# A change to a kernel

A Trainium2 kernel in Tile. Each change is traced through the code before it is run; then its result is given, and at the end why.

## The inputs

From the reference program:

~~~python
D_MODEL = 1024
BATCH = 1
SEQ = 512
DEPTH = 2
HEAD_DIM = 64
NSA_HEADS = 8
NSA_KV_GROUPS = 2
NSA_HPG = NSA_HEADS // NSA_KV_GROUPS
CMP_LEN = 32
CMP_STRIDE = 16
CMP_HIDDEN = 256
SEL_BLOCK = 64
SEL_TOPK = 16
WINDOW = 512
NSA_QBLOCK = 64
FORCE_BONUS = 1e4
GLA_HEADS = 4
GLA_DK = 32
GLA_DV = 64
GLA_RANK = 16
GLA_TAU = 16.0
GLA_CHUNK = 64
SG_GROUPS = 4
SG_CH = 64
SG_CHUNK = 128
NSA_W = NSA_HEADS * HEAD_DIM
GLA_W = GLA_HEADS * GLA_DV
SG_W = SG_GROUPS * SG_CH
D_MIX = NSA_W + GLA_W + SG_W
KV_W = NSA_KV_GROUPS * HEAD_DIM
IN_SIZES = (NSA_W, KV_W, KV_W, KV_W, KV_W, KV_W, KV_W, NSA_HEADS * 3,
            GLA_HEADS * GLA_DK, GLA_HEADS * GLA_DK, GLA_W, GLA_RANK, GLA_W, 2 * SG_W)
D_IN = sum(IN_SIZES)
D_FF = -(-8 * D_MODEL // (3 * 256)) * 256
ROPE_THETA = 10000.0
NORM_EPS = 1e-6
kernel_name = "hybrid_nsa_gla_gmlp_trunk"
_drawn_inputs = setup_inputs
def setup_inputs(seed: int = 0) -> dict:
    key = jax.random.key(seed)
    ks = jax.random.split(key, 32)
    L = DEPTH
    res = (2.0 * DEPTH) ** -0.5
    def nrm(k, shape, scale):
        return jax.random.normal(k, shape, jnp.float32) * scale
    def gain(k, shape):
        return 1.0 + nrm(k, shape, 0.02)
    return {
        "x": nrm(ks[0], (BATCH, SEQ, D_MODEL), 1.0),
        "attn_norm": gain(ks[1], (L, D_MODEL)),
        "w_in": nrm(ks[2], (L, D_MODEL, D_IN), D_MODEL ** -0.5),
        "cmp_pos_k": nrm(ks[3], (L, CMP_LEN, HEAD_DIM), 0.1),
        "cmp_w1_k": nrm(ks[4], (L, CMP_LEN * HEAD_DIM, CMP_HIDDEN), (CMP_LEN * HEAD_DIM) ** -0.5),
        "cmp_w2_k": nrm(ks[5], (L, CMP_HIDDEN, HEAD_DIM), CMP_HIDDEN ** -0.5),
        "cmp_pos_v": nrm(ks[6], (L, CMP_LEN, HEAD_DIM), 0.1),
        "cmp_w1_v": nrm(ks[7], (L, CMP_LEN * HEAD_DIM, CMP_HIDDEN), (CMP_LEN * HEAD_DIM) ** -0.5),
        "cmp_w2_v": nrm(ks[8], (L, CMP_HIDDEN, HEAD_DIM), CMP_HIDDEN ** -0.5),
        "gla_w_up": nrm(ks[9], (L, GLA_RANK, GLA_HEADS * GLA_DK), GLA_RANK ** -0.5),
        "gla_b_up": nrm(ks[10], (L, GLA_HEADS * GLA_DK), 0.1),
        "gla_norm": gain(ks[11], (L, GLA_DV)),
        "sg_ln_g": gain(ks[12], (L, SG_W)),
        "sg_ln_b": nrm(ks[13], (L, SG_W), 0.02),
        "sg_w": nrm(ks[14], (L, SG_GROUPS, SG_CHUNK, SG_CHUNK), SG_CHUNK ** -0.5),
        "sg_b": 1.0 + nrm(ks[15], (L, SG_GROUPS, SG_CHUNK), 0.1),
        "w_out": nrm(ks[16], (L, D_MIX, D_MODEL), D_MIX ** -0.5 * res),
        "ffn_norm": gain(ks[17], (L, D_MODEL)),
        "w_gate": nrm(ks[18], (L, D_MODEL, D_FF), D_MODEL ** -0.5),
        "w_up": nrm(ks[19], (L, D_MODEL, D_FF), D_MODEL ** -0.5),
        "w_down": nrm(ks[20], (L, D_FF, D_MODEL), D_FF ** -0.5 * res),
        "final_norm": gain(ks[21], (D_MODEL,)),
    }
def setup_inputs(seed=0):
    import zlib
    import numpy as np
    out = dict(_drawn_inputs(seed))
    spreads = {}
    factors = {'attn_norm': 4.717,
     'cmp_pos_k': 8.0,
     'cmp_pos_v': 12.782,
     'gla_b_up': 5.962,
     'gla_norm': 8.0,
     'sg_ln_g': 8.0,
     'sg_ln_b': 8.0,
     'ffn_norm': 4.949,
     'final_norm': 7.546}
    for name, (base, spread) in spreads.items():
        noise = np.random.default_rng([zlib.crc32(name.encode()), seed]).standard_normal(out[name].shape)
        drawn = base * np.exp(spread * noise) if base else spread * noise
        out[name] = __import__('jax').numpy.asarray(drawn.astype(out[name].dtype))
    for name, factor in factors.items():
        out[name] = (out[name] * factor).astype(out[name].dtype)
    return out
~~~

## The kernel

This version passes the check below. Parts that the changes do not touch are left out, as marked.

~~~python
import math
from contextlib import ExitStack
import numpy as np
import concourse.bass as bass
import concourse.tile as tile
from concourse import mybir
from concourse._compat import with_exitstack
F32 = mybir.dt.float32
F32R = mybir.dt.float32r
BF16 = mybir.dt.bfloat16
I32 = mybir.dt.int32
U8 = mybir.dt.uint8
AF = mybir.ActivationFunctionType
ALU = mybir.AluOpType
AX = mybir.AxisListType
P = 128
SEQ = 512
D = 1024
L = 2
KT = D // P
NT = SEQ // P
DFF = 2816
NF = DFF // P
H = 8
G = 2
HD = 64
NC_ = 31
GH = 4
DK = 32
DV = 64
EPS = 1e-6
NEG = -1e30
WPRI = 400
WU = (5, 2, 1)
EPRI = 600
EP = {}
JS = 3
XPOOL = (1,)
WPOOL = {}
WSITE = {}
XKP = ()
SORD = (3, 2, 1, 0)
TT = "tttt"
ATAGS = "gggggggg"
OT = "o"
P0B = (3, 3, 2, 2)
PREP = {(0, 0): (("q", 0), ("q", 1)), (0, 1): (("c", 0),), (0, 3): (("d", 0),), (1, 0): (("q", 2),), (2, 0): (("q", 3),), (2, 3): (("c", 1),),
        (4, 0): (("d", 1),)}
NBOTH = 2
ISP = (3, 1, 0)
ISA = (2,)
PBK = {"g": 2, "s": 3, "t": 2, "o": 1}
JG = ((0,), (1,), (2, 3))
BTAGS = "ggsssgto"
# ... lines 55 to 60 stand in the diff
def shape_constants():
    half = HD // 2
    inv = (1.0 / (np.float32(10000.0) ** (np.arange(half, dtype=np.float32) / np.float32(half)))).astype(np.float32)
    def rope_tab(pos):
        ang = (pos.astype(np.float32)[:, None] * inv[None, :]).astype(np.float32).astype(np.float64)
        c, s = np.cos(ang), np.sin(ang)
        return np.concatenate([c, c, -s, s], axis=1).astype(np.float32)
    tok = rope_tab(np.arange(SEQ)).reshape(NT, P, 2, HD).transpose(1, 2, 0, 3)
    rope = np.ascontiguousarray(tok).reshape(P, 2 * NT * HD)
    cend = np.arange(NC_) * 16 + 31
    ct = rope_tab(np.concatenate([cend, cend]))
    ropec = np.zeros((P, 2 * HD), np.float32)
    ropec[: 2 * NC_] = ct
    j = np.arange(P)
    i = np.arange(P)
    tsel = np.zeros((P, 9, P), np.float32)
    lmask = np.zeros((P, 7, 64), np.float32)
    for l, s in enumerate(LEVELS):
        for t in range(P):
            b = t // (2 * s) * (2 * s)
            m = b + s
            if t >= m:
                tsel[m : t + 1, l, t] = 1
            else:
                tsel[t + 1 : m, l, t] = 1
        up = np.array([b * 2 * s + s + r for b in range(P // (2 * s)) for r in range(s)])
        ub = up // (2 * s)
        lmask[:, l, :] = ((j[:, None] // (2 * s) == ub[None, :]) & (j[:, None] % (2 * s) < s)).astype(np.float32)
    tsel[:, 7, :] = j[:, None] > i[None, :]
    tsel[:, 8, :] = j[:, None] <= i[None, :]
    eye8 = np.eye(P, dtype=np.float32)
    masks8 = np.concatenate([lmask.reshape(P, 448), eye8], axis=1)
    t = np.arange(SEQ).reshape(NT, P)
    cm = np.zeros((P, NT, 32), np.float32)
    for n in range(NT):
        bad = (np.concatenate([cend, [10 ** 6]])[None, :] > t[n][:, None])
        cm[:, n, :] = np.where(bad, NEG, 0.0)
    mb = np.concatenate([np.eye(P), cm.reshape(P, -1)], axis=1).astype(np.float32)
    hones = np.zeros((P, GH), np.float32)
    for h in range(GH):
        hones[h * DK : (h + 1) * DK, h] = 1
    triu = (j[:, None] <= i[None, :]).astype(np.float32)
    fold = np.zeros((2, 64, 2 * NC_), np.float32)
    r31 = np.arange(NC_)
    fold[0, 0, :] = 1
    fold[0, 1 + r31, r31] = 1
    fold[0, 33 + r31, NC_ + r31] = 1
    fold[1, r31, r31] = 1
    fold[1, 32 + r31, NC_ + r31] = 1
    fold[1, 63, :] = 1
    fold = np.repeat(fold, 2, axis=1).transpose(1, 0, 2)
    cf = np.concatenate([rope, ropec, triu, hones,
                         np.ones((P, 1), np.float32), fold.reshape(P, -1)], axis=1).astype(np.float32)
    r64 = np.arange(64)
    am = np.zeros((64, SEQ), np.float32)
    am[:] = np.tile(np.where(i[None, :] < 2 * r64[:, None], MHI, np.where(i[None, :] == 2 * r64[:, None], 1.0, 0.0)), (1, NT))
    bb = np.zeros((64, P), np.float32)
    bb[r64, 2 * r64] = -MBIG / MHI
    bb[r64, 2 * r64 + 1] = -MBIG
    bm = np.zeros((64, 7, P), np.float32)
    for c in MDIAG:
        bm[:, c, :] = bb
    return {"am": am, "bm": bm.reshape(64, 7 * P), "eye": np.eye(P, dtype=np.float32), "cf": cf, "tsel": tsel.reshape(P, -1), "cm": np.concatenate([masks8, mb], axis=1).astype(np.float32)}
class K:
    pass
@with_exitstack
def trunk_kernel(ctx: ExitStack, tc: tile.TileContext, a, out):
    nc = tc.nc
    sq_d = 1.0 / D
    cp = ctx.enter_context(tc.tile_pool(name="cp", bufs=1))
    wp = ctx.enter_context(tc.tile_pool(name="wp", bufs=1))
    kp = ctx.enter_context(tc.tile_pool(name="kp", bufs=1))
    sm = ctx.enter_context(tc.tile_pool(name="sm", bufs=1))
    pp = ctx.enter_context(tc.tile_pool(name="pp", bufs=1, space=bass.MemoryType.PSUM))
    uid = [0]
    def nm(s):
        uid[0] += 1
        return f"{s}_{uid[0]}"
    PB = PBK
    banks = pp.tile([P, 8, 512], F32, name="banks")
# ... lines 141 to 145 left out
    def small(n, tag, bufs=4, dt=F32):
        return sm.tile([P, n], dt, tag=tag, name=nm(tag), bufs=bufs)
    sm.tile([P, 32], F32, name="pad_sm")
    ident = cp.tile([P, P], F32, name="ident")
# ... lines 150 to 173 left out
        cmr = wp.tile([P, 1024], F32, tag="raw", name="cmr", bufs=3)
# ... lines 175 to 188 left out
    q.dma_start(ident, a["eye"])
# ... lines 190 to 195 left out
    gtr = nc.tensor.transpose(gps0[:, 0:16], ga_raw, ident[0:16, 0:16])
# ... lines 197 to 200 left out
    def load_vectors():
# ... lines 202 to 209 left out
        nc.tensor.transpose(vps[:, 0:P], raw0[:, 0:P], ident)
# ... lines 211 to 221 left out
    xT = cp.tile([P, KT, SEQ], F32, name="xT")
# ... lines 223 to 247 left out
    def kt_tile():
        return kp.tile([P, 2, 2, SEQ], F32R, tag="kt", name=nm("kt"), bufs=6)
# ... lines 250 to 262 left out
            raw = wp.tile([P, 1024], F32, tag="raw", name=nm("raw"), bufs=3)
        loads(raw)
        return w_split(n, raw, pri, hl)
    def w_split(n, raw, pri=WPRI, hl=None):
        if hl is None:
            hl = wp.tile([P, 2, 1024], F32R, tag="hl", name=nm("hl"), bufs=4)
# ... lines 269 to 278 left out
        hl = w_unit(nk * w, loads, pri, raw, hl)
# ... lines 280 to 286 left out
    class Norm:
        def __init__(self):
            self.acc = sm.tile([P, SEQ], F32, tag="nacc", name=nm("nacc"), bufs=1)
            self.n = 0
        def add(self, src):
            if self.n == 0:
                nc.scalar.activation(self.acc, src, AF.Square)
            else:
                s = sm.tile([P, SEQ], F32, tag="nsq", name=nm("nsq"), bufs=1)
# ... lines 296 to 307 left out
        def broadcast(self):
            ps = psum("t")
            for t in range(NT):
                nc.tensor.transpose(ps[:, t * P : (t + 1) * P], self.r[:, t : t + 1].to_broadcast([P, P]), ident)
            rb = sm.tile([P, SEQ], F32, tag="rb", name=nm("rb"), bufs=1)
# ... lines 313 to 325 left out
    with tc.tile_pool(name="x0", bufs=1, reuse_waits="tile") as xp:
# ... lines 327 to 339 left out
        first = x_pair(0, 0, 256)
        er = []
        def e_load(q, k0):
            raw = xp.tile([P, D], F32, name=nm("er"))
            er.append((k0, 2, raw))
# ... lines 345 to 348 left out
        held = e_load(nc.sync, 2)
        tc.add_manual_dep(held.ins, first.ins.name, mybir.DependencyInfo(mybir.DependencyClass.Sync, mybir.DependencyReason.DATA),
                          reason="first loads alone")
        with tc.issue_after(held.ins):
# ... lines 353 to 358 left out
        def turn(n, m0, tag):
            ps = psum(tag)
            for m in range(2):
                for t in range(2):
                    nc.tensor.transpose(ps[:, (2 * m + t) * P : (2 * m + t + 1) * P], xs_[n][:, t, (m0 + m) * P : (m0 + m + 1) * P], ident)
            tk = slice(2 * n * P, (2 * n + 2) * P)
            hls = [[xkt[m0 // 2][:, m, s_, tk] for s_ in range(2)] for m in range(2)]
# ... lines 366 to 371 left out
            def keep():
                (nc.vector.tensor_copy if n else nc.scalar.copy)(xT[:, m0 : m0 + 2, tk], ps.rearrange("p (m t) -> p m t", m=2))
            return keep
        def weights(n):
            k0, nk, raw = er[n]
            hl = wp.tile([P, 2, 1024], F32R, tag="hl", name=nm("hl"), bufs=4)
# ... lines 378 to 381 left out
            eu.append((hl.rearrange("p s (k c) -> p s k c", k=2), k0, nk))
            return last
        pw = [psum("g") for _ in range(2)]
        with tc.issue_after(gtr.ins):
            keeps = [turn(0, 0, "s")]
        with tc.issue_after(his[0].ins):
            last = weights(0)
        for n in range(4):
            for p, q in ((0, 0), (1, 0), (0, 1)):
                for kk in range(2):
                    for t in range(2):
                        ins = nc.tensor.matmul(pw[t], xkt[n][:, kk, p, t * P : t * P + P], eu[n][0][:, q, kk, :],
                                               start=n == 0 and p + q + kk == 0, stop=n == 3 and q == 1 and kk == 1)
                with tc.issue_after(ins.ins):
                    if p + q == 0:
                        if n < 3:
                            keeps.append(turn(0, 2 * n + 2, "sst"[n]))
                            last = weights(n + 1)
                        else:
                            with tc.issue_after(los[0].ins):
                                sumsq(0)
                                sumsq(1)
                            keeps.append(turn(1, 0, "s"))
                    elif n == 3:
                        keeps.append(turn(1, 2 if p else 4, "os"[q]))
                        with tc.issue_after(his[0].ins):
# ... lines 408 to 410 left out
        with tc.issue_after(ins.ins):
            keeps.append(turn(1, 6, "s"))
# ... lines 413 to 424 left out
    class Ops:
        def __init__(self, gcols, kts, fp):
# ... lines 427 to 429 left out
            self.t = {5: kt_tile(), 6: kt_tile(), 7: fp.tile([P, 2, 2, SEQ], F32R, name=nm("op7"))}
        def at(self, i, kt, s_):
            if i in self.t:
                c = kt % 2 * 256
                return self.t[i][:, kt // 2, s_, c : c + 256]
            c = 256 if i in (3, 4) else 0
            return self.kts[(2 if i in (2, 4) else 0) + kt // 2][:, kt % 2, s_, c : c + 256]
        def need(self, i):
# ... lines 438 to 441 left out
            for kt in range(4):
# ... lines 443 to 446 left out
                a_, s_ = self.a[:, kt, :], self.s[:, kt, :]
                if i == 5:
                    nc.scalar.activation(a_, x21, AF.Copy, scale=g0)
                    stt(s_, x22, g1, a_, op0=ALU.mult, op1=ALU.subtract)
                    split_psum(hi, lo, s_)
                elif i == 6:
                    stt(s_, x11, g0, s_, op0=ALU.mult, op1=ALU.add)
                    turned(hi, lo, s_)
# ... lines 455 to 457 left out
                elif i == 0:
                    stt(s_, x12, g1, s_, op0=ALU.mult, op1=ALU.subtract)
                else:
                    turned(hi, lo, s_)
    def o_transposed(src, kt):
        for kk in range(2):
            ps = psum("t")
            for t in range(NT):
                nc.tensor.transpose(ps[:, t * P : (t + 1) * P], src[:, t, kk * P : (kk + 1) * P], ident)
            split_psum(kt[:, kk, 0, :], kt[:, kk, 1, :], ps)
    def mixer(l, norm, xkt, eu=None):
# ... lines 469 to 515 left out
        def units(c0, w, nks):
            us, k0 = [], 0
            for nk in nks:
                us.append((w_rows(w_in, k0 * P, nk, c0, w), k0, nk))
                k0 += nk
            return us
        with tc.tile_pool(name=f"mx{l}", bufs=1, reuse_waits="tile") as mp:
            def tmp(n=SEQ, dt=F32):
                return mp.tile([P, SEQ], dt, tag="tmp", name=nm("tmp"), bufs=6)[:, 0:n]
# ... lines 525 to 533 left out
            with tc.tile_pool(name=f"ma{l}", bufs=1, reuse_waits="tile") as ap:
                uv = ap.tile([P, NT, SEQ], F32, name=nm("uv"))
# ... lines 536 to 550 left out
                for g in range(4):
                    nc.tensor.transpose(wps[:, g * P : (g + 1) * P], wraw[:, g * P : (g + 1) * P], ident)
# ... lines 553 to 611 left out
                    raw = wp.tile([P, 1024], F32, tag="raw", name=nm("raw"), bufs=3)
# ... lines 613 to 626 left out
                def compressed(w_i):
# ... lines 628 to 642 left out
                    if w_i == 0:
# ... lines 644 to 655 left out
                        nc.tensor.transpose(kps[:, 0:62], kcd[0:62].rearrange("p a d -> p (a d)"), ident[0:62, 0:62])
# ... lines 657 to 697 left out
                def c1_units():
                    us, k0 = [], 0
                    for nk in (3, 3, 2):
# ... lines 701 to 706 left out
                        us.append((hl[:, :, 0 : nk * 296].rearrange("p s (k c) -> p s k c", k=nk), k0, nk))
# ... lines 708 to 711 left out
                def turn_ga(t):
                    nc.tensor.transpose(gps[0:17, t * P : (t + 1) * P], gas[t], ident)
# ... lines 714 to 734 left out
                ghl = [mp.tile([P, SEQ], F32R, tag="qr", name=nm("ghl"), bufs=4) for _ in range(2)]
                split_psum(ghl[0], ghl[1], gd)
                qkT = [mp.tile([P, SEQ], F32, tag="qr", name=nm("gqk"), bufs=4) for _ in range(2)]
# ... lines 738 to 769 left out
            with tc.tile_pool(name=f"mg{l}", bufs=1, reuse_waits="tile") as gp:
# ... lines 771 to 793 left out
                for n in range(2):
                    ats.append(gp.tile([P, GH, P], F32, name=nm("at")))
# ... lines 796 to 798 left out
                def logits(t, groups):
                    E = Es.get(t)
                    if E is None:
                        E = Es[t] = gp.tile([P, 9, P], F32, tag="E", name=nm("E"), bufs=2)
                    for n in groups:
# ... lines 804 to 807 left out
                        ins = nc.scalar.activation(E[:, c0:c1, :].rearrange("p l i -> p (l i)"), ps, AF.Exp, scale=1.0 / 16)
                    return ins
                def factors(t):
                    E = Es[t]
# ... lines 812 to 824 left out
                def diagonal(t):
                    for h in range(GH):
                        nc.scalar.activation(ats[t % 2][:, h, :], ident, AF.Copy, scale=diag[:, t, h : h + 1])
                def pick(t):
# ... lines 829 to 831 left out
                    for lv in reversed(range(2, 7)):
# ... lines 833 to 837 left out
                        ins = nc.vector.copy_predicated(av, mv, ps.rearrange("p h (b s) -> p h b s", s=s))
                    return ins
# ... lines 840 to 850 left out
                def carry(t):
                    E = Es[t]
                    kps = banks[:, 7, 0:P]
                    nc.tensor.transpose(kps, E[:, 7, :], ident)
# ... lines 855 to 866 left out
                with tc.issue_after(logits(0, (0, 1)).ins):
                    diagonal(0)
                factors(0)
                for t in range(NT):
# ... lines 871 to 886 left out
                    if t < NT - 1:
                        with tc.issue_after(picked.ins):
# ... lines 889 to 903 left out
            with tc.tile_pool(name=f"mt{l}", bufs=1, reuse_waits="tile") as tp_:
                km2 = [tp_.tile([P, 2, SEQ], F32R, name=nm("km2")) for _ in range(G)]
                km1 = [tp_.tile([P, 2, 7, P], F32R, name=nm("km1")) for _ in range(G)]
                qm1 = [tp_.tile([P, SEQ], F32R, name=nm("qm1")) for _ in range(GH)]
# ... lines 908 to 911 left out
                def prep_k(g, b):
                    kd = tmp()
                    c = (b * G + g) * HD
                    nc.vector.tensor_copy(kd.rearrange("p (t r d) -> p t r d", t=NT, r=2),
                                          kr[:, :, c : c + HD].unsqueeze(2).to_broadcast([P, NT, 2, HD]))
                    ps = psum("t")
                    for t in range(NT):
                        nc.tensor.transpose(ps[:, t * P : (t + 1) * P], kd[:, t * P : (t + 1) * P], ident)
                    hi = km2[g][64:128, b, :]
                    nc.scalar.copy(hi, ps[64:128, :])
                    nc.vector.tensor_tensor(km2[g][0:64, b, :], ps[64:128, :], hi.bitcast(F32), op=ALU.subtract)
                for g in range(G):
                    for b in range(2):
                        prep_k(g, b)
                    hi = km2[g][64:128].rearrange("p b (n c) -> p b n c", c=P)
# ... lines 927 to 932 left out
                def ev_q(t, ps):
                    q3 = ps.rearrange("p (h d) -> p h d", h=H)
                    rc = rq[:, t : t + 1]
                    t1 = mp.tile([P, SEQ], F32, tag="qr", name=nm("qr"), bufs=4)
                    t2 = tmp()
                    a1 = t1.rearrange("p (h d) -> p h d", h=H)
                    a2 = t2.rearrange("p (h d) -> p h d", h=H)
                    nc.vector.scalar_tensor_tensor(a1, q3, rc, cosb[:, t, :].unsqueeze(1).to_broadcast([P, H, 64]),
                                                   op0=ALU.mult, op1=ALU.mult)
                    nc.vector.scalar_tensor_tensor(a2[:, :, 0:32], q3[:, :, 32:64], rc,
                                                   sinb[:, t, 0:32].unsqueeze(1).to_broadcast([P, H, 32]),
                                                   op0=ALU.mult, op1=ALU.mult)
                    nc.vector.scalar_tensor_tensor(a2[:, :, 32:64], q3[:, :, 0:32], rc,
                                                   sinb[:, t, 32:64].unsqueeze(1).to_broadcast([P, H, 32]),
                                                   op0=ALU.mult, op1=ALU.mult)
                    (nc.vector if t == NT - 1 else nc.gpsimd).tensor_tensor(t1, t1, t2, op=ALU.add)
                    qrs.append(t1)
                site("q")
                proj_tok(units(C_Q, 512, (2, 2, 2, 2)), 512, ev_q, inside=lambda: o_transposed(osb, okt[2]))
                qst = [kp.tile([P, GH, SEQ], F32R, tag="kt", name=nm("qst"), bufs=6) for _ in range(G)]
                def prep_q(hp):
                    ps = psum("t")
                    for t in range(NT):
                        nc.tensor.transpose(ps[:, t * P : (t + 1) * P], qrs[t][:, hp * P : (hp + 1) * P], ident)
                    for hh in range(2):
                        hs = slice(64 * hh, 64 * hh + 64)
                        h = 2 * hp + hh
                        q_ = qst[h // GH][:, h % GH, :]
                        nc.scalar.copy(q_[0:64], ps[hs, :])
                        nc.vector.tensor_tensor(q_[64:128], ps[hs, :], q_[0:64].bitcast(F32), op=ALU.subtract)
                pcT, pcs = {}, {}
                def prep_c(g):
                    pc = tmp()
                    pc3 = pc.rearrange("p (a c) -> p a c", c=32)
                    for i2 in range(2):
                        cs = psum("s")
                        cv = cs.rearrange("p (a s c) -> p a s c", s=2, c=32)
                        for a_ in range(8):
                            i, h4 = 2 * i2 + a_ // 4, a_ % 4
                            qs = qst[g][:, h4, i * P : (i + 1) * P]
                            nc.tensor.matmul(cv[:, a_], qs, kcst[:, :, g, :], start=a_ == 0, stop=False, skip_group_check=True)
                        for b_ in range(2):
                            nc.tensor.matmul(cv[:, 4 * b_ : 4 * b_ + 4, 0, :], identb,
                                             cmask[:, 2 * i2 + b_, :].unsqueeze(1).to_broadcast([P, 4, 32]),
                                             start=False, stop=b_ == 1, skip_group_check=True)
                        pv = pc3[:, 8 * i2 : 8 * i2 + 8, :]
                        nc.scalar.copy(pv, cv[:, :, 0, :])
                        nc.vector.tensor_tensor(pv, pv, cv[:, :, 1, :], op=ALU.add)
                    nmx = small(16, "cnm", 2)
                    nc.vector.tensor_reduce(nmx, pc3, axis=AX.X, op=ALU.max)
                    nc.vector.tensor_scalar(nmx, nmx, -1e29, None, op0=ALU.max)
                    nc.vector.tensor_tensor(pc3, pc3, nmx.unsqueeze(2).to_broadcast([P, 16, 32]), op=ALU.subtract)
                    nc.scalar.activation(pc, pc, AF.Exp)
                    cd = small(16, "cd", 2)
                    nc.vector.tensor_reduce(cd, pc3, axis=AX.X, op=ALU.add)
                    nc.vector.tensor_scalar(cd, cd, 0.5, None, op0=ALU.max)
                    nc.vector.reciprocal(cd, cd)
                    gvw = gates.rearrange("p t (h b) -> p t h b", b=3)[:, :, g * GH : (g + 1) * GH, 0]
                    nc.vector.tensor_tensor(cd.rearrange("p (t h) -> p t h", t=NT), cd.rearrange("p (t h) -> p t h", t=NT),
                                            gvw, op=ALU.mult)
                    nc.vector.tensor_tensor(pc3, pc3, cd.unsqueeze(2).to_broadcast([P, 16, 32]), op=ALU.mult)
                    pcs[g] = pc
                def prep_d(g):
                    ps = psum("t")
                    for i in range(NT):
                        nc.tensor.transpose(ps[:, i * P : (i + 1) * P], pcs[g][:, i * P : (i + 1) * P], ident)
                    if g == 0:
                        pt = tp_.tile([P, 2, SEQ], F32R, name=nm("pcT"))
                        pt = [pt[:, 0, :], pt[:, 1, :]]
                    else:
                        pt = [mp.tile([P, SEQ], F32R, tag="qr", name=nm("pcT"), bufs=4) for _ in range(2)]
                    split_psum(pt[0], pt[1], ps)
                    pcT[g] = pt
                def prep(h, at):
                    for f, i in PREP.get((h, at), ()):
                        if f == "q":
                            prep_q(i)
                        elif f == "c":
                            prep_c(i)
                        else:
# ... lines 1013 to 1018 stand in the diff
                    kt = okt[hp // 2]
                    oc = tmp()
                    for hh in range(2):
                        h = 2 * hp + hh
                        g, h4 = h // GH, h % GH
                        prep(h, 0)
                        qa = qm1[h % GH]
                        for n in range(h, h + 2) if h < H - 1 else ():
                            if n == 0 or n > h:
                                load_q(n)
                        O = psum(OT[h % len(OT)])
                        first = True
                        for br in range(2):
                            if br == 1:
                                prep(h, 2)
                            if br == 0:
                                dens = [small(NT, "den", 4) for _ in range(2)]
                                both = []
                                for i in range(NBOTH):
                                    n = P * (i + 1)
                                    S = psum("s")
# ... lines 1040 to 1047 stand in the diff
                                    for b_ in range(2):
                                        p_ = tp_.tile([P, n], F32, tag=f"P{i}", name=nm("P"), bufs=P0B[i])
                                        nc.scalar.activation(p_, S3[:, b_], AF.Exp, bias=nmx[:, b_ : b_ + 1],
                                                             accum_out=dens[b_][:, i : i + 1])
                                        pb.append(p_)
                                    both.append(pb)
                            den = dens[br]
                            ps_ = [pb[br] for pb in both]
                            for i in range(NBOTH, NT):
                                n = P * (i + 1)
                                S = psum("s")
# ... lines 1059 to 1066 stand in the diff
                                nc.scalar.activation(p_, S[:, 0:n], AF.Exp, bias=nmx, accum_out=den[:, i : i + 1])
                                ps_.append(p_)
                            if br == 0:
                                prep(h, 1)
                            rc, rr = small(NT, "rc", 4), small(1, "rr", 4)
                            nc.vector.reciprocal(rc, den)
                            nc.gpsimd.tensor_tensor(rr, rc[:, 2:3], gates[:, 2:3, 3 * h + 1 + br], op=ALU.mult)
                            for i in SORD:
                                if i in ISP:
                                    nc.gpsimd.tensor_scalar(ps_[i], ps_[i], rc[:, i : i + 1], gates[:, i, 3 * h + 1 + br : 3 * h + 2 + br], op0=ALU.mult, op1=ALU.mult)
                                else:
                                    nc.scalar.activation(ps_[i], ps_[i], AF.Copy, scale=rr)
                            lhc = vcb[:, g, h4].rearrange("p s d -> p (s d)")
                            for js in (JG if h == 0 and br == 0 else JG[::-1]):
                                T = psum(TT[js[0]])
# ... lines 1082 to 1088 stand in the diff
                                    split_psum(pt[:, 0, :], pt[:, 1, :], T[:, 0:c])
                                else:
# ... lines 1091 to 1106 stand in the diff
                                    first = False
                                    c += n
                        prep(h, 3)
                        hs = slice(64 * hh, 64 * hh + 64)
                        ls = slice(64 - 64 * hh, 128 - 64 * hh)
                        if h == 0:
                            nc.tensor.matmul(O, lhc, pcT[g][0], start=False, stop=False)
                            nc.tensor.matmul(O, lhc, pcT[g][1], start=False, stop=True)
# ... lines 1115 to 1120 stand in the diff
        site("o%d" % k0)
        for mq in range(KT // 2):
            u = w_rows(a["w_out"][l], k0 * P, 4, mq * 256, 256)
            for b in range(2):
                ps = psum(tags[2 * mq + b])
                for kk in range(4):
                    o_ = okt[(k0 + kk) // 2]
                    mm3(ps, u[:, 0, kk, b * P : (b + 1) * P], u[:, 1, kk, b * P : (b + 1) * P],
                        o_[:, kk % 2, 0, :], o_[:, kk % 2, 1, :], kk == 0, kk == 3)
                residual_out(2 * mq + b, ps, g_ffn(l), kts, nrm, mq > 1)
        if nrm is not None:
            with tc.issue_after(last_hi[0].ins):
                for m in range(4, KT):
                    nrm.add(xT[:, m, :])
    def token_major(xt):
        for t in range(NT):
            for h in range(2):
                ps = psum("t")
                for m in range(4):
                    nc.tensor.transpose(ps[:, m * P : (m + 1) * P], xT[:, 4 * h + m, t * P : (t + 1) * P], ident)
                nc.scalar.copy(xt[:, t, h * 512 : (h + 1) * 512], ps)
    def down_tok(l, xt, fl, acts):
        for h in range(2):
            c = slice(h * 512, (h + 1) * 512)
            def two(k):
                def loads(raw):
                    n = 2 if fl[k + 1] == fl[k] + 1 else 1
                    for i in range(0, 2, n):
                        r0 = fl[k + i] * P
                        nc.sync.dma_start(raw[:, i * 512 : (i + n) * 512].rearrange("p (k c) -> p k c", k=n),
                                          a["w_down"][l][r0 : r0 + n * P, c].rearrange("(k p) c -> p k c", p=P))
                return w_unit(1024, loads).rearrange("p s (k c) -> p s k c", k=2)
            us = [two(k) for k in range(0, len(acts), 2)]
            for tp in range(2):
                ps = [psum(x) for x in ("tt", "ot", "to", "tt")[2 * h + tp]]
                for k, b in sorted(((k, b) for k in range(len(acts)) for b in range(2)), key=lambda i: i[0] + 2 * i[1]):
                    tk = slice((2 * tp + b) * P, (2 * tp + b + 1) * P)
                    u = us[k // 2][:, :, k % 2, :]
                    mm3(ps[b], acts[k][:, 0, tk], acts[k][:, 1, tk], u[:, 0], u[:, 1], k == 0, k == len(acts) - 1)
                for b in range(2):
                    nc.vector.tensor_tensor(xt[:, 2 * tp + b, c], xt[:, 2 * tp + b, c], ps[b], op=ALU.add)
    def finish(l, fp, xt, fl, acts, after):
        nk = len(acts)
        gf = fp.tile([P, D], F32, tag="act", name="gf", bufs=8)
        nc.scalar.dma_start(gf, a["final_norm"].rearrange("(o d) -> o d", o=1).to_broadcast([P, D]))
        us = []
        for k in range(nk):
            hl = kt_tile().rearrange("p a b c -> p a (b c)") if k < 2 else None
            raw = fp.tile([P, 1024], F32, tag="wy", name=nm("wy"), bufs=2) if k < 2 else None
            if k < 2:
                with tc.issue_after(after.ins):
                    us.append(w_rows(a["w_down"][l], fl[k] * P, 1, 0, D, 0, raw, hl)[:, :, 0, :])
            else:
                us.append(w_rows(a["w_down"][l], fl[k] * P, 1, 0, D, 0, raw, hl)[:, :, 0, :])
        for t in range(NT):
            tk = slice(t * P, (t + 1) * P)
            ps = [psum(x) for x in ("gg", "ss", "so", "tt")[t]]
            cuts = ((0, 512), (512, 1024)) if t < NT - 1 else ((0, 512), (512, 768), (768, 1024))
            nh = len(cuts)
            if nh == 3:
                ps.append(psum("s"))
            kh = [(k, h) for k in range(nk) for h in range(2)] if t < NT - 1 else [(k, h) for h in range(nh) for k in range(nk)]
            for k, h in kh:
                c0, c1 = cuts[h]
                u = us[k][:, :, c0:c1]
                mm3(ps[h][:, 0 : c1 - c0], acts[k][:, 0, tk], acts[k][:, 1, tk], u[:, 0], u[:, 1], k == 0, k == nk - 1)
            ss = small(NT, "nvar", 2)
            pre = small(NT, "nv", 2)[:, 0:1]
            ygt = [fp.tile([P, SEQ], F32, tag="ft", name=nm("yg"), bufs=6) for _ in range(2)]
            ys = ygt
            for h, (c0, c1) in enumerate(cuts):
                c = slice(c0, c1)
                y = xt[:, t, c]
                nc.vector.tensor_tensor(y, y, ps[h][:, 0 : c1 - c0], op=ALU.add)
                sq = fp.tile([P, SEQ], F32, tag="ft", name=nm("fsq"), bufs=6)
                nc.scalar.activation(sq[:, 0 : c1 - c0], y, AF.Square, accum_out=ss[:, h : h + 1])
                yg = ygt[c0 // 512][:, c0 % 512 : c0 % 512 + c1 - c0]
                (nc.vector if t == NT - 1 else nc.gpsimd).tensor_tensor(yg, y, gf[:, c], op=ALU.mult)
                if h < nh - 1:
                    nc.vector.tensor_scalar(pre, ss[:, 0:1], -0.5 * sq_d, -0.5 * EPS, op0=ALU.mult, op1=ALU.add) if h == 0 else \
# ... lines 1201 to 1206 left out
            nc.sync.dma_start(out[0, tk, 0:512], xt[:, t, 0:512])
            nc.vector.tensor_scalar(xt[:, t, 512:D], ys[1], r, None, op0=ALU.mult)
            nc.scalar.dma_start(out[0, tk, 512:D], xt[:, t, 512:D])
    def ffn(l, fp, norm, kts, ops, kts_next, nrm_next, g_next):
        site("ffn")
        HF = DFF // 2
        def t_():
            return fp.tile([P, SEQ], F32, tag="ft", name=nm("ft"), bufs=6)
        hp_, hn_, cc = small(NT, "rh", 2), small(NT, "rq", 2), small(NT, "cc", 2)
        zb0 = fp.tile([P, KT, SEQ], F32, name=nm("zb"))
# ... lines 1217 to 1224 left out
        def plain_block(fl):
            acts, rb = [], None
            steps = [5, 6, 7, 0]
            def through(pss):
# ... lines 1229 to 1234 left out
                act = fp.tile([P, 2, SEQ], F32R, tag="act", name=nm("act"), bufs=8)
                split_psum(act[:, 0, :], act[:, 1, :], ux)
                acts.append(act)
            for n, f in enumerate(fl):
                pss, us = [], []
                for mat, tag in (("w_gate", "g"), ("w_up", "s")):
                    u = w_rows(a[mat][l], 0, 8, f * P, P)
                    pss.append(psum(tag))
                    us.append(u)
# ... lines 1244 to 1246 left out
                for bk in ks:
# ... lines 1248 to 1253 left out
                    ins = mm3(pss[b], us[b][:, 0, k, :], us[b][:, 1, k, :], x_[:, k % 2, 0, :], x_[:, k % 2, 1, :], k == 0, k == KT - 1)
# ... lines 1255 to 1258 left out
                if n and steps:
                    ops.need(steps.pop(0))
            return acts
        def quads(mat, c0, w, copy, use, pri=WPRI):
# ... lines 1263 to 1270 left out
                    return wp.tile([P, 1024], F32, tag="raw", name=nm("raw"), bufs=3)
# ... lines 1272 to 1274 left out
            def plain(k0, half):
                us = []
                for u in range(2):
                    raw = raw_("raw", 3)
                    load(raw, k0, half, u)
                    us.append(view(w_split(2 * w, raw, pri)))
                return us
            def summed(k0, half, k1, half1, tag):
                raws, us = [], []
                for u in range(2):
# ... lines 1285 to 1287 left out
                    raws.append(raw)
                    us.append(view(w_split(2 * w, raw, pri)))
                return raws, us
            def product(i, us, ps, start, stop):
                for tt in range(2):
                    tk = slice(tt * P, (tt + 1) * P)
                    for kt in range(4):
                        u = us[kt // 2][:, :, kt % 2, :]
                        mm3(ps[tt][:, 0:w], ops.at(i, kt, 0)[:, tk], ops.at(i, kt, 1)[:, tk], u[:, 0], u[:, 1],
# ... lines 1297 to 1307 left out
            C = [psum(x) for x in "so"]
            X, us = summed(0, 0, 0, 1, "wx")
            product(5, us, C, True, True)
            yield
            Y, us = [], []
            for u in range(2):
# ... lines 1314 to 1317 left out
                Y.append(raw)
                us.append(view(w_split(2 * w, X[u], pri)))
# ... lines 1320 to 1325 left out
            with tc.high_priority(offset=EPRI):
                for tt in range(2):
                    use(2 + tt, 1, copy(2 + tt, 1, A[tt][:, 0:w]), C[tt][:, 0:w])
            yield
            us = [view(w_split(2 * w, Y[u], pri)) for u in range(2)]
            product(3, us, C, False, True)
            with tc.high_priority(offset=EPRI):
                for tt in range(2):
                    use(tt, 1, c12[tt], C[tt][:, 0:w])
            yield
            us = []
            for u in range(2):
# ... lines 1338 to 1341 left out
                us.append(view(w_split(2 * w, X[u], pri)))
# ... lines 1343 to 1373 left out
        def turned(n, half):
            f0, nb = parts[n]
            res = []
            for b in range(nb):
                ps = psum("tsto"[b])
                for t in range(NT):
                    nc.tensor.transpose(ps[:, t * P : (t + 1) * P], zb[:, 2 * t + half, b * P : (b + 1) * P], ident)
                act = fp.tile([P, 2, SEQ], F32R, tag="act", name=nm("act"), bufs=8)
                split_psum(act[:, 0, :], act[:, 1, :], ps)
                res.append(act)
# ... lines 1384 to 1404 left out
        for n, (f0, nb) in enumerate(parts):
# ... lines 1406 to 1437 left out
            for m in range(KT):
                e = early[m] if last and m < 2 else down_m(fl, acts, m, nb, w, last)
                ps = list(e)[-1]
                if last and m % 2 == 0:
                    kts_next.append(kt_tile())
# ... lines 1443 to 1460 left out
def kernel(**inputs):
# ... lines 1462 to 1471 left out
    out = nc.dram_tensor("out_0_dram", (1, SEQ, D), F32, kind="ExternalOutput").ap()
# ... lines 1473 to 1476 left out
~~~

## The check

Each version is built for the chip and then run in the instruction-level simulator with its race detector on. The run must end, and the outputs must be finite and agree with the reference within bounds. A version can fail by a data race, a semaphore race, a deadlock, NaN or inf, wrong values, a read of memory that it has not written, or a refusal by the build. The simulator fills memory that was never written with NaN and refuses most reads of bytes that still belong to an earlier tile. Tile gives a tile its slot at its first write; tiles of one tag take their slots in the order in which the code first writes them, while other ready work may be reordered; a deadlock over slots is found when the kernel is built.

## Change 1, to the kernel above

~~~diff
--- before.py
+++ after.py
@@ -55,6 +55,7 @@
 PARTS = ((0, 3), (3, 4), (7, 4))
 MBIG, MHI = 2.0 ** 48, 2.0 ** 78
 MDIAG = (1, 4, 5, 6)
+PIPE = (("T2", 0), ("S0", 1), ("S1", 1), ("S2", 1), ("T1", 0), ("S3", 1), ("C", 0), ("V2", 0), ("T0", 0), ("V1", 0), ("V0", 0))
 LEVELS = (64, 32, 16, 8, 4, 2, 1)
 C_Q, C_KC, C_VC, C_KS, C_GT, C_GQ, C_GV, C_GA, C_GR, C_UV = (
     0, 512, 640, 768, 1280, 1304, 1560, 1816, 1832, 2088)
@@ -1013,6 +1014,9 @@
                             prep_d(i)
                 def load_q(h):
                     (nc.gpsimd.tensor_copy if h > 1 else nc.scalar.copy)(qm1[h % GH][0:64], qst[h // GH][0:64, h % GH, :])
+                steps = {}
+                def step(key, ins):
+                    steps.setdefault(key, []).append(ins.ins)
                 for hp in range(H // 2):
                     if hp % 2 == 0:
                         okt[hp // 2] = kt_tile()
@@ -1040,8 +1044,8 @@
                                     S3 = S[:, 0 : 2 * n].rearrange("p (b k) -> p b k", b=2)
                                     tk = slice(i * P, (i + 1) * P)
                                     kd = km1[g][:, :, 0:2, :] if i else km1[g][:, :, 6, :]
-                                    nc.tensor.matmul(S3, qst[g][:, h4, tk], km2[g][:, :, 0:n], start=True, stop=False)
-                                    nc.tensor.matmul(S3, qa[:, tk], kd, start=False, stop=True)
+                                    step((f"S{i}", 2 * h), nc.tensor.matmul(S3, qst[g][:, h4, tk], km2[g][:, :, 0:n], start=True, stop=False))
+                                    step((f"S{i}", 2 * h), nc.tensor.matmul(S3, qa[:, tk], kd, start=False, stop=True))
                                     nmx = small(2, "nmx", 8)
                                     nc.vector.tensor_reduce(nmx, S3, axis=AX.X, op=ALU.max, negate=True)
                                     pb = []
@@ -1059,8 +1063,8 @@
                                 tk = slice(i * P, (i + 1) * P)
                                 kd = km1[g][:, br, 0:6, :]
                                 kd = kd.rearrange("p (n s) c -> p n s c", s=2)[:, :, 0, :] if i == 2 else kd.rearrange("p (o x) c -> p o x c", o=2)[:, :, 0:3:2, :]
-                                nc.tensor.matmul(S[:, 0:n], qst[g][:, h4, tk], km2[g][:, br, 0:n], start=True, stop=False)
-                                nc.tensor.matmul(S[:, 0:n], qa[:, tk], kd, start=False, stop=True)
+                                step((f"S{i}", 2 * h + br), nc.tensor.matmul(S[:, 0:n], qst[g][:, h4, tk], km2[g][:, br, 0:n], start=True, stop=False))
+                                step((f"S{i}", 2 * h + br), nc.tensor.matmul(S[:, 0:n], qa[:, tk], kd, start=False, stop=True))
                                 nmx = small(1, "nmx", 8)
                                 nc.vector.tensor_reduce(nmx, S[:, 0:n], axis=AX.X, op=ALU.max, negate=True)
                                 p_ = tp_.tile([P, n], F32, tag=f"P{i}", name=nm("P"), bufs=P0B[i])
@@ -1082,7 +1086,7 @@
                                 c = 0
                                 for j in js:
                                     for i in range(j, NT):
-                                        nc.tensor.transpose(T[:, c : c + P], ps_[i][:, j * P : (j + 1) * P], ident)
+                                        step((f"T{js[0]}", 2 * h + br), nc.tensor.transpose(T[:, c : c + P], ps_[i][:, j * P : (j + 1) * P], ident))
                                         c += P
                                 if js[0] < JS:
                                     pt = mp.tile([P, 2, c], F32R, tag="PT", name=nm("PT"), bufs=3)
@@ -1091,16 +1095,16 @@
                                     pf = mp.tile([P, c], F32, tag="PT", name=nm("PT"), bufs=3)
                                     nc.scalar.copy(pf, T[:, 0:c])
                                 if first and h > 0:
-                                    nc.tensor.matmul(O, lhc, pcT[g][0], start=True, stop=False)
-                                    nc.tensor.matmul(O, lhc, pcT[g][1], start=False, stop=False)
+                                    step(("C", 2 * h), nc.tensor.matmul(O, lhc, pcT[g][0], start=True, stop=False))
+                                    step(("C", 2 * h), nc.tensor.matmul(O, lhc, pcT[g][1], start=False, stop=False))
                                     first = False
                                 c = 0
                                 for j in js:
                                     n = SEQ - j * P
                                     lhs = vst[:, j, br, g].rearrange("p s d -> p (s d)")
                                     if js[0] < JS:
-                                        nc.tensor.matmul(O[:, j * P : SEQ], lhs, pt[:, 0, c : c + n], start=first, stop=False)
-                                        nc.tensor.matmul(O[:, j * P : SEQ], lhs, pt[:, 1, c : c + n], start=False, stop=h > 0 and br == 1 and j == 0)
+                                        step((f"V{js[0]}", 2 * h + br), nc.tensor.matmul(O[:, j * P : SEQ], lhs, pt[:, 0, c : c + n], start=first, stop=False))
+                                        step((f"V{js[0]}", 2 * h + br), nc.tensor.matmul(O[:, j * P : SEQ], lhs, pt[:, 1, c : c + n], start=False, stop=h > 0 and br == 1 and j == 0))
                                     else:
                                         nc.tensor.matmul(O[:, j * P : SEQ], lhs.bitcast(F32), pf[:, c : c + n],
                                                          start=False, stop=False)
@@ -1115,6 +1119,12 @@
                         nc.scalar.copy(oc[hs, :], O[ls, :])
                         nc.vector.tensor_tensor(oc[hs, :], oc[hs, :], O[hs, :], op=ALU.add)
                     split_psum(kt[:, hp % 2, 0, :], kt[:, hp % 2, 1, :], oc)
+                order = [(s_, u + lag) for u in range(-4, 2 * H + 4) for s_, lag in PIPE if (s_, u + lag) in steps and u + lag > (0 if s_[0] in "TV" else -1)]
+                for prev, then in zip(order, order[1:]):
+                    for later in steps[then]:
+                        for earlier in steps[prev]:
+                            tc.add_manual_dep(later, earlier.name, mybir.DependencyInfo(
+                                mybir.DependencyClass.NoSync, mybir.DependencyReason.DATA), reason="attention order")
             return okt
     def out_proj(l, okt, k0, kts, nrm, tags=None):
         tags = tags or ATAGS
~~~

### Trace

1. The hunks, in order.
 - Hunk 1 adds `PIPE`, eleven (step, lag) pairs.
 - Hunk 2 adds the dict `steps` and `step(key, ins)`, which stores `ins.ins`.
 - Hunk 3 wraps the two matmuls of S0 and S1 under key `2 * h` (tag "s", 3 banks).
 - Hunk 4 wraps those of S2 and S3 under `2 * h + br`.
 - Hunk 5 wraps the transposes into `T` (tag "t", 2 banks).
 - Hunk 6 wraps the C and V matmuls into `O` (tag "o", 1 bank).
 - Hunk 7 links consecutive steps of `order` with NoSync edges. No shape, index, pool or operand changes.

2. Are the new objects usable? `gtr = nc.tensor.transpose(...)` is followed by `gtr.ins`, and `ins = nc.tensor.matmul(...)` by `ins.ins`, so both calls return something with `.ins`. The call has the form of `tc.add_manual_dep(held.ins, first.ins.name, ...)`: the first argument is the later instruction. Here that is `later, earlier.name`, the same direction. `steps` and `step` are bound before the head loop. All wrapped instructions are on TensorE, where matmuls start and complete in program order according to the Trainium skill's TensorE page, so an edge with no semaphore suffices between them. Data dependencies keep their own waits.

3. The order by hand, with unit = 2h + br.
 - u = -1 gives S0(0), S1(0), S2(0), S3(0).
 - u = 0: `u + lag > 0` for T and V drops T(0) and V(0). C(0) was never stored, because that step needs `h > 0`. S0(1) and S1(1) do not exist. What remains is S2(1), S3(1).
 - u = 1 gives T2(1), S0(2), S1(2), S2(2), T1(1), S3(2), V2(1), T0(1), V1(1), V0(1).
 - u = 2 gives T2(2), S2(3), T1(2), S3(3), C(2), V2(2), T0(2), V1(2), V0(2).
 - u = 15 gives T2(15), T1(15), V2(15), T0(15), V1(15), V0(15). No S(16) exists.
 Each key appears once, so the chain alone is acyclic.

4. Where does the chain invert the code's order? S(u+1) goes ahead of T1, V2, T0, V1 and V0 of unit u; T1 goes ahead of C and V2; T0 goes ahead of V1. The question is whether any S(u+1) needs, through a bank or a slot, something the chain puts after it. That would be a cycle and a build failure.

5. "s" banks. Per head the writes are S0, S1, S2(2h), S3(2h), S2(2h+1), S3(2h+1). The chain holds the same sequence, so first-write order agrees. Taking the banks in turn, each tile waits for the tile three earlier: S0(2h+2) for S3(2h), S1(2h+2) for S2(2h+1), S2(2h+2) for S3(2h+1), S3(2h+2) for S0(2h+2). Such a bank is freed when its exponentials have run, which need `P{i}` slots.

6. `P` slots, from `P0B = (3, 3, 2, 2)`.
 - P0 and P1 take one tile per unit, both units of a head being written from one S. P0(2h+2) needs P0(2h-1) dead, and P0(2h+3) needs P0(2h) dead. Their last reader in the units above 0 is T0, since `for i in range(j, NT)` with j = 0 reads all four; in unit 0 T1 reads P1 after it. T0(2h) is before T2(2h+1), hence before S0(2h+2).
 - P2 and P3 have two slots. For u above 1, P2(u+1) needs T0(u-1), which is before T2(u) and so before S2(u+1); P2(2) needs T2(0), which is unchained. P3 is the same.
 With only two slots for P0 the second tile would have needed T0(2h+1), behind S3(2h+2) in the chain; three slots close that.

7. Small tiles. `nmx` has 8 slots and six uses per head, each dead after its own exponentials. `den` has 4 slots and two per head, so head h+1 needs head h-1's, last read by `nc.vector.reciprocal(rc, den)` ahead of T2(2h-1). `rc` and `rr` have four slots at one per unit. None reaches forward.

8. "t" banks and `PT`. The code writes T2, T1, T0 for every unit above 0, as the chain does. T0(u) waits for T2(u)'s bank, freed by `split_psum` into `pt`. `PT` has 3 slots: pt2(u) needs V2(u-1), pt1(u) needs V1(u-1), pt0(u) needs V0(u-1), all before T2(u). For unit 1 the previous tiles are pt0(0), pt1(0), pt2(0), read by V(0). Those are unchained and need only T(0), S(0) and O. Putting T0(u) before V1(u) therefore needs three live `pt` tiles, which is the count available.

9. "o" bank. O(h) is first written by C(2h) and waits for the `oc` copies of head h-1, whose last matmul V0(2h-1) is earlier in the chain. Inside O, C starts the group and V2, V1, V0 follow in code order, so `start` still comes first and `stop` last. T0 between them writes another bank, so it clears no bit of O's: the Trainium skill's PSUM page limits that clearing to the bank written. Head 0's two `pcT` matmuls are unchained. O(0) must end before C(2), so prep_d(0) must run: its "t" turn is after T0(1) and before T2(2), and C(2) follows T2(2). That agrees.

10. The unchained preparation work.
 - prep_c(0) takes "s" between S3(0) and S2(1), reading `qst[0]`, filled by q0 and q1 at (0, 0).
 - prep_c(1), at (2, 3), takes two "s" banks between S3(5) and S0(6). S0(6) runs ahead of T1(5), so prep_c(1) must not need T1(5) or V0(5). It reads `qst[1]` from q2 and q3; q3's "t" turn is after T0(3) and before T2(4). Its `tmp` is first written before `oc` of head 2, since `prep(h, 3)` stands ahead of the `oc` copy. No path leads to unit 5's tail.
 - prep_d(1) takes "t" between T0(7) and T2(8), while S0(8) may already have run. It needs `pcs[1]` and two "qr" slots, whose `qrs` occupants were last read by q3. It closes.

11. Query operands of an early S. S0(2) reads head 1 (q0), S0(4) head 2 (q1), S0(8) head 4 (q2 at (1, 0)), S0(12) head 6 (q3 at (2, 0)). `load_q` for head h+1 is written in head h, and overwrites `qm1[(h+1) % 4]`, last read by head h-3. All writers exist under these names and none waits for the previous unit's V steps.

12. An edge to an instruction traced later, T1(u) on S2(u+1), is new here: earlier uses point backward. Scheduling happens when the context exits, and the call records an edge by name, with both ends traced by then. `psum`'s body is left out; the counts above hold for banks taken in turn.

13. Forecast: no operand, flag or value changes, and every inverted pair was free of a path back. The riskiest access is S0(2h+2) ahead of T1(2h+1), whose exponentials need two P0 tiles; `P0B = (3, 3, 2, 2)` with T0(2h) earlier in the chain closes it. What remains is a deadlock through unprinted lines. A pass is expected.

Verdict before the run: it passes the check (chance of passing: 83 in 100).

### Result

The version passed the check.

## Why change 1 passed

A near version deadlocked:

~~~text
DeadlockException: Deadlock detected!
Tile hl_472_3185 (needed by I-3186, InstTensorCopy from kernel.py::271) is waiting for a slot of tag 'hl' of pool 'wp' (bufs=4); all of that tag's slots are held by hl_447_3013, hl_450_3052, hl_454_3093, hl_456_3128.
Tile raw_477_3246 (needed by I-3247, InstDMACopy from kernel.py::278) is waiting for a slot of tag 'raw' of pool 'wp' (bufs=3); all of that tag's slots are held by raw_471_3183, raw_473_3188, raw_475_3241.
If the tiles on a line above must be live at the same time, raise bufs= for their tag or give some of them another tag.
  line 1483, in kernel: with _tile.TileContext(nc) as tc:
~~~

From that version to this one:

~~~diff
--- before.py
+++ after.py
@@ -1120,5 +1120,5 @@
                         nc.vector.tensor_tensor(oc[hs, :], oc[hs, :], O[hs, :], op=ALU.add)
                     split_psum(kt[:, hp % 2, 0, :], kt[:, hp % 2, 1, :], oc)
-                order = [(s_, u + lag) for u in range(-4, 2 * H + 4) for s_, lag in PIPE if (s_, u + lag) in steps]
+                order = [(s_, u + lag) for u in range(-4, 2 * H + 4) for s_, lag in PIPE if (s_, u + lag) in steps and u + lag > (0 if s_[0] in "TV" else -1)]
                 for prev, then in zip(order, order[1:]):
                     for later in steps[then]:
~~~

The place most likely to break is unit 0. `for js in (JG if h == 0 and br == 0 else JG[::-1])` makes the code write T0, T1, T2 there, while every later unit writes T2, T1, T0. `PIPE` always lists T2, then T1, then T0.

In the passing version, `u + lag > (0 if s_[0] in "TV" else -1)` drops the six T and V steps of unit 0 from `order`. The chain then does not reverse them, and it holds T and V steps only of units whose T order agrees with it.

The near version lacks that test, and the two versions differ only in that line. Its chain put T2(0) before T1(0) before T0(0). Tag "t" has 2 banks of the one tile `banks`. Taken in turn, T2(0) reuses T0(0)'s bank, so it must wait for T0(0) and its `split_psum`, which the chain put after T2(0). The `PT` tiles of unit 0 are first written in the order pt0, pt1, pt2, yet the chain put V2(0), which reads pt2(0), ahead of T0(0), which pt0(0) is filled from. V2(0) before V0(0) also reverses O, whose group V0(0) opens with `start=first`.

The message names neither pair, only `hl` and `raw` weight tiles: likely later weight units whose readers sat behind the stuck attention. First writes in code order within a tag, which decides the `PT` pair, is a stated rule of the check; the reversal is in the code. Nothing reached a chip.

The trace in hindsight. Step 3 ("drops T(0) and V(0)") with step 8 ("T2, T1, T0 for every unit above 0, as the chain does") decided it, though neither step says that unit 0 runs the other way and would deadlock if chained.

Step 8 is false where it says T0 before V1 "therefore needs three live `pt` tiles": `PIPE` puts V2 ahead of T0, so at most two are live there, pt1 and pt0; the three slots suffice all the more.

Step 13 names the `P0` slots as riskiest; the near run shows unit 0's order breaking. A two-slot `P0B` was not run. Step 4 is false where it puts all of S(u+1) ahead of T1(u): `PIPE` lists S3 after T1, as step 3's own list shows. Step 12's doubt about edges to later-traced instructions is settled by the pass. Steps 5 and 8 rest on `psum`, left out, for banks taken in turn.

To carry over. When manual order edges chain steps across loop trips, check each trip whose step order differs from the rest, here the first, against the first-write order of the tags those steps use.
